# A change to a kernel

A Trainium2 kernel in raw Bass. Each change is traced through the code before it is run; then its result is given, and at the end why.

## The inputs

From the reference program:

~~~python
D_MODEL = 1024
BATCH = 1
SEQ = 256
DEPTH = 1
MLA_HEADS = 8
MLA_Q_RANK = 384
MLA_KV_RANK = 256
MLA_NOPE_DIM = 128
MLA_ROPE_DIM = 64
MLA_V_DIM = D_MODEL // MLA_HEADS
ROPE_THETA = 10000.0
Q_BLOCK = 128
DIL_GROUPS = ((128, 1), (512, 4), (2048, 16))
DIL_HEADS = 8
DIL_HEAD_DIM = D_MODEL // DIL_HEADS
N_DIL_HEADS = len(DIL_GROUPS) * DIL_HEADS
REL_BUCKETS = 32
REL_MAX_DIST = 1024
N_EXPERTS = 16
EC_CAPACITY_FACTOR = 2
D_FF_EXPERT = 2 * D_MODEL
N_BRANCHES = 2
NORM_EPS = 1e-6
NEG_INF = -1e30
COLS_DIL = len(DIL_GROUPS) * 3 * DIL_HEADS * DIL_HEAD_DIM
SPLIT_SIZES = (MLA_Q_RANK, MLA_KV_RANK, MLA_ROPE_DIM, COLS_DIL, N_BRANCHES * D_MODEL)
D_IN = sum(SPLIT_SIZES)
DEPTH_2 = 2
N_MIXERS = 2
N_SSD_LAYERS = (DEPTH_2 + N_MIXERS - 1) // N_MIXERS
N_LRU_LAYERS = DEPTH_2 // N_MIXERS
SSD_EXPAND = 2
SSD_D_INNER = SSD_EXPAND * D_MODEL
SSD_HEADDIM = 64
SSD_HEADS = SSD_D_INNER // SSD_HEADDIM
SSD_GROUPS = 4
SSD_HPG = SSD_HEADS // SSD_GROUPS
SSD_D_STATE = 128
def setup_inputs(seed=0):
    out = dict(first_inputs(seed))
    for name, value in second_inputs(seed + 1).items():
        if name != "x":
            out[name + "_2"] = value
    return out
def setup_inputs(seed=0):
    import zlib
    import numpy as np
    out = dict(_drawn_inputs(seed))
    spreads = {}
    factors = {'g_norm_mix': 6.433,
     'g_q_lat': 8.0,
     'g_kv_lat': 8.0,
     'g_norm_ffn': 3.61,
     'ssd_conv_b_2': 3.615,
     'lru_b_in_2': 2.698,
     'lru_conv_b_2': 2.911,
     'lru_b_gx_2': 26.328,
     'lru_b_ga_2': 46.653,
     'lru_b_out_2': 3.82,
     'ffn_conv_b_2': 4.27}
    for name, (base, spread) in spreads.items():
        noise = np.random.default_rng([zlib.crc32(name.encode()), seed]).standard_normal(out[name].shape)
        drawn = base * np.exp(spread * noise) if base else spread * noise
        out[name] = __import__('jax').numpy.asarray(drawn.astype(out[name].dtype))
    for name, factor in factors.items():
        out[name] = (out[name] * factor).astype(out[name].dtype)
    return out
~~~

## The kernel

This version passes the check below. Parts that the changes do not touch are left out, as marked.

~~~python
from contextlib import ExitStack
import concourse.bass as bass
from concourse import mybir
F32 = mybir.dt.float32
BF16 = mybir.dt.bfloat16
I32 = mybir.dt.int32
ALU = mybir.AluOpType
ACT = mybir.ActivationFunctionType
AX = mybir.AxisListType
P = 128
T = 256
TC = T // P
D = 1024
KD = D // P
EPS = 1e-6
NEG = -1e30
Q_RANK, KV_RANK = 384, 256
HEADS, NOPE, ROPE = 8, 128, 64
GROUPS = 3
N_EXP, CAP = 16, 32
COL_KV = Q_RANK
COL_DIL = Q_RANK + KV_RANK + ROPE
COL_GATE = COL_DIL + GROUPS * 3 * D
# ... lines 24 to 29 stand in the diff
PI_3 = TWO_PI - PI_1 - PI_2
ROUND = 12582912.0
# ... lines 32 to 49 left out
def column_map():
    at, pieces, tile = {}, [], 0
    for group in ROW_TILES:
        p = 0
        for name, rows in group:
# ... lines 55 to 64 left out
    return at, pieces, tile
COL, PIECES, N_TILES = column_map()
# ... lines 67 to 79 stand in the diff
LOOPED = ("ffn0", "ffn1")
def early_stream():
    out = ["ada"] * 4 + ["mla_in"] * 2 + ["gates", "uq", "uq", "ukv"] + ["gates"] * 3
# ... lines 83 to 87 left out
def ada_after(j):
    if j < 4:
        return 4 + j
    return 3 + j if 5 <= j <= 8 else None
class Stream:
    def __init__(self):
        self.pos, self.slots, self.need, self.frees, self.incs, self.first = {}, {}, {}, {}, {}, {}
        loads, last = [0] * RING_MOE, [-1] * RING_MOE
        def put(name, phys, p, dmas=1):
            for d in (self.pos, self.slots, self.need, self.frees, self.incs):
                d.setdefault(name, [])
            loads[phys] += dmas
            self.first.setdefault(name, p)
            self.pos[name].append(p)
            self.slots[name].append(phys)
            self.need[name].append(16 * loads[phys])
            self.frees[name].append(last[phys] + 1)
            self.incs[name].append(1)
            last[phys] = p
# ... lines 107 to 144 left out
def proj_done(sems, used, t):
# ... lines 146 to 148 left out
    return sems["pj_ps"], sum(not x[3] for x in A_TILES[:t + 1])
# ... lines 150 to 174 left out
        done += {"mix1": 1, "final": 0}.get(name, chunks)
    return out
# ... lines 177 to 184 stand in the diff
        "h2t_ps", "h2t_ready", "diag_ready", "selb_ps", "sel_ready", "gi_in", "gi_ps", "gi_ready",
        "comb_ready", "xg_ps", "xe_ev", "sg_done", "hd_done", "ht_ps", "ht_ev", "ye_a", "ye_b", "y_ps", "y_acc",
# ... lines 187 to 193 left out
def program(nc, A, out):
    with ExitStack() as ctx:
# ... lines 196 to 198 left out
        slot_in = [ctx.enter_context(nc.semaphore(f"slot_in{i}")) for i in range(RING_MOE)]
        used = ctx.enter_context(nc.semaphore("used"))
        arena = sb("arena", RING_MOE * SLOT + N_MISC)
        const = sb("const", N_CONST)
        cols = sb("cols", N_TILES * P)
        xT_ = sb("xT", KD * T)
        hT_ = sb("hT", KD * T)
# ... lines 206 to 208 left out
        tiny = sb("tiny", 720)
        zb = sb("zb", P, BF16)
        PS = ctx.enter_context(nc.psum_tensor("PS", [P, 8, 512], F32))
        def cst(name):
            a, n = CONST[name]
# ... lines 214 to 220 stand in the diff
        def slot(i, k, n, base=0):
            return arena[:, i * SLOT + base:i * SLOT + base + k * n].rearrange("p (k n) -> p k n", n=n)
        def view(tile, at, k, n):
            return tile[:, at:at + k * n].rearrange("p (k n) -> p k n", n=n)
        mod = tiny[:, 0:48]
        A1, A2, condT = tiny[:, 48:56], tiny[:, 56:64], tiny[:, 64:72]
# ... lines 227 to 233 stand in the diff
        lam_c, lam_a, lam_b, lam_d = (tiny[:, 656 + 16 * i:666 + 16 * i] for i in range(4))
        S4, S6, S8, MISC = 4 * SLOT, 6 * SLOT, 8 * SLOT, RING_MOE * SLOT
        KG = (T, 64, 16)
# ... lines 237 to 243 stand in the diff
        dq = [view(arena, S6 + 1536 * g, 2, T) for g in range(GROUPS)]
        dk = [view(arena, S6 + 1536 * g + 512, 2, T) for g in range(GROUPS)]
        dv = [view(arena, S6 + 1536 * g + 1024, 2, 256) for g in range(GROUPS)]
        prob = [view(arena, S8 + 1024 * i, 2, 512) for i in range(2)]
# ... lines 248 to 251 left out
        dist, delta = view(arena, S8 + 8 * T, 2, T), view(arena, S8 + 10 * T, 2, T)
        qhl = arena[:, S8 + 12 * T:S8 + 12 * T + 4]
        cq_raw, ckv_raw = view(arena, S8, 3, T), view(arena, S8 + 768, 2, T)
        kpe_raw, qpe_raw = arena[:, S8 + 1280:S8 + 1536], view(arena, S8 + 1536, 4, T)
# ... lines 256 to 263 stand in the diff
        cosT, sinT, ropet = (arena[:, MISC + 6368 + T * i:MISC + 6624 + T * i] for i in range(3))
        mtmp = [arena[:, MISC + 7136 + T * i:MISC + 7392 + T * i] for i in range(2)]
        wr = view(arena, MISC + 7648, 8, 32)
        lgT = arena[:, MISC + 7136:MISC + 7392]
# ... lines 268 to 294 left out
        def by_class(ap):
            return ap.rearrange(perm, l=16, a=4, r=4)
        def by_class_out(ap):
            return ap.rearrange("p (r a l) -> p r a l", l=16, a=4, r=4)
# ... lines 299 to 304 left out
        w_ada, w_in = krows(A["w_ada"][0]), krows(A["w_in"][0])
        w_uq, w_ukv, w_out = krows(A["w_uq"][0]), krows(A["w_ukv"][0]), krows(A["w_out"][0])
# ... lines 307 to 316 left out
        def row_piece(name, r0, tile, p, n):
            a = A[name]
            return rows[p:p + n, tile, :], bass.AP(a.tensor, a.offset + r0 * P, [[P, n], [1, P]])
        block = ctx.enter_context(nc.Block())
        @block.sync
        def _(sp):
            def load(name, j, dst, src):
                if ST.frees[name][j]:
                    sp.wait_ge(used, ST.frees[name][j])
                sp.dma_start(dst, src).then_inc(slot_in[ST.slots[name][j]], 16)
            def at(name, j, k, n, base=0):
                return slot(ST.slots[name][j], k, n, base)
            def load_ada(j):
                g, jj = j // 4, j % 4
                load("ada", j, at("ada", j, 2, 2048), w_ada[:, 2 * jj:2 * jj + 2, 2048 * g:2048 * g + 2048])
            def load_gates(j):
                load("gates", j, at("gates", j, 8, 512), w_in[:, :, COL_GATE + 512 * j:COL_GATE + 512 * j + 512])
            def load_dil(j):
                for half in range(2):
                    q, i = (2 * j + half) // 9, (2 * j + half) % 9
                    panel = 3 * (i // 2) + i % 2 if i < 6 else 3 * (i - 6) + 2
                    c = COL_DIL + panel * D + 256 * q
# ... lines 339 to 346 stand in the diff
            small(alog, bass.AP(A["ssd_a_log_2"].tensor, 0, [[0, P], [1, SSD_H]]))
            for hh in range(2):
                with nc.allow_non_contiguous_dma(reason="16 values a partition"):
                    sp.dma_start(dskip[64 * hh:64 * hh + 64, :],
                                  bass.AP(A["ssd_d_2"].tensor, hh, [[0, 64], [2, 16]])
# ... lines 352 to 371 stand in the diff
                    src = (w_gate, w_up)[j // 4][:, bass.ds(e, 1), 2 * (j % 4):2 * (j % 4) + 2, :].rearrange("p o k n -> p (o k) n")
                    dst = slot(si, 2, 2048)
                else:
# ... lines 375 to 387 stand in the diff
                expert_panel(0, q, q)
            with sp.Fori(0, 5) as i:
                for v in range(36):
                    sp.wait_ge(used, 36 * i + p0 + v + 1)
                    expert_panel(3 * i + (9 + v) // 12, (9 + v) % 12, v % RING_MOE)
            for q in range(N_PANELS - 3, N_PANELS):
                sp.wait_ge(used, p0 + q - RING_MOE + 1)
# ... lines 395 to 402 left out
            def ffn_stream(name, layer):
                up, down = krows(A["ffn_w_up_2"][layer]), krows(A["ffn_w_down_2"][layer])
                q0 = ST.first[name]
                def part(i, j):
# ... lines 407 to 410 left out
                    else:
                        sp.dma_start(slot(TAIL_SLOT[j], 4, D), down[:, bass.ds(4 * b - 4, 4), :]).then_inc(slot_in[TAIL_SLOT[j]], 16)
                for j in (0, 1, 3, 4, 5):
                    if ST.frees[name][j]:
                        sp.wait_ge(used, ST.frees[name][j])
                    part(0, j)
                with sp.Fori(1, 4) as i:
                    for j in range(6):
                        sp.wait_ge(used, q0 + 6 * i + j - 5)
                        part(i, j)
                sp.wait_ge(used, q0 + 19)
                sp.dma_start(slot(TAIL_SLOT[0], 4, D), down[:, 28:32, :]).then_inc(slot_in[TAIL_SLOT[0]], 16)
# ... lines 423 to 427 left out
            sp.dma_start(slot(g, NL, P, NL * P), lru_ga).then_inc(slot_in[g], 16)
# ... lines 429 to 432 left out
            for c in range(TC):
                sp.wait_ge(s["out_ev"], 4 * c + 4)
                sp.dma_start(out[0, c * P:(c + 1) * P, :], xout[:, c, :]).then_inc(s["out_stored"], 16)
            sp.wait_ge(s["out_stored"], 16 * TC)
# ... lines 437 to 447 left out
                    pool.wait_ge(s["x_new"], 32)
                    pool.memset(pads[:, :, 0:3], 0.0).then_inc(s["pads_zero"], 1)
# ... lines 450 to 463 stand in the diff
                    ins = act.activation(cols[:, P * t:P * t + n], PS[:, b, P * (t % 4):P * (t % 4) + n], ACT.Copy)
                ins.then_inc(s["cols_ready"], 1)
            act.wait_ge(s["rows_t"], 1)
            cols_copy(0, [0])
            act.wait_ge(s["cols_ready"], 1)
            act.activation(condT, cols[:, COL["c"]:COL["c"] + 8], ACT.Silu).then_inc(s["cond_ready"], 1)
            for b in range(4):
                act.wait_ge(s["x_t"], b + 1)
                act.activation(xT_[:, 512 * b:512 * b + 512], PS[:, 2 + b, :], ACT.Copy).then_inc(s["x_ready"], 1)
            def squares(name, src, ready, dst=sq, bias_col=None):
                for p in range((NORM[name][1] + 1) // 2):
# ... lines 475 to 480 left out
                    else:
                        for u in range(n):
                            c = bias_col + 2 * p + u
                            ins = act.activation(dst[:, 2 * p + u, :], src(p, n)[:, u, :], ACT.Square,
                                                 bias=cols[:, c:c + 1])
                    ins.then_inc(s["sq_ready"], 1)
            def root(name):
                i, _, width, _ = NORM[name]
                act.wait_ge(s["ss_ps"], i + 1)
                if i:
                    act.wait_ge(s["rstd_ready"], i)
                act.activation(stdt[:, :], PS[:, norm_bank(name), 0:T], ACT.Sqrt, bias=eps,
                               scale=1.0 / width).then_inc(s["std_ready"], 1)
            def norm_act(name, src, ready, first=(), bias_col=None):
                for sem, v in first:
                    act.wait_ge(s[sem], v)
                act.wait_ge(s["ss_ps"], NORM[name][0])
# ... lines 498 to 505 left out
            act.wait_ge(s["rope_ready"], 2)
            act.activation(sinT, ropet, ACT.Sin).then_inc(s["rope_ready"], 1)
            act.activation(cosT, half_turn, ACT.Sin).then_inc(s["rope_ready"], 1)
            def ada_row(g):
                act.wait_ge(used, ST.pos["ada"][4 * g + 3] + 1)
                act.activation(arow, PS[:, 7 if g else 6, :], ACT.Copy).then_inc(s["ada_row"], 1)
# ... lines 512 to 520 stand in the diff
            act.wait_ge(s["pos_done"], 1)
            act.wait_ge(s["rope_ready"], 4)
            for t in range(3):
                evac(t, cq_raw[:, t, :])
# ... lines 525 to 531 stand in the diff
            root("lat_q")
            evac(7, gaT[:, 1, :])
# ... lines 534 to 543 stand in the diff
            for h in range(HEADS):
                evac(22 + h, kn[:, h, :])
            for i in range(4):
# ... lines 547 to 552 stand in the diff
                if 2 <= a < 8:
                    act.wait_ge(s["pt_ps"], a - 1)
                for c in range(TC):
                    src = PS[:, 2 * (a % 2), T * c:T * c + T] if a < 8 else prob[a % 2][:, c, :]
                    act.activation(prob[a % 2][:, c, 0:w], src, ACT.Exp,
                                   bias=nmx[:, a % 2, c:c + 1], scale=MLA_SCALE if a < 8 else 1.0,
                                   accum_out=den[:, a % 2, c:c + 1]).then_inc(s["p_exp"], 1)
            def pt_copy(a):
# ... lines 561 to 563 left out
                if a < 8:
                    act.activation(probT[a % 2][:, 0:512], PS[:, 2 * (a % 2) + 1, :], ACT.Copy).then_inc(s["pt_ev"], 1)
                else:
                    for b in range(2):
                        act.activation(probT[a % 2][:, 512 * b:512 * b + 512], PS[:, 2 * (a % 2) + b, :],
                                       ACT.Copy).then_inc(s["pt_ev"], 1)
            for a in range(HEADS + 2):
# ... lines 571 to 575 left out
                if a >= 2:
                    act.wait_ge(s["o_ps"], a - 1)
                    act.activation(oaT[:, a - 2, :], PS[:, 2 * (a % 2) + 1, 0:T], ACT.Copy).then_inc(s["o_ev"], 1)
            act.wait_ge(s["pj_ev"], DIL_0)
# ... lines 580 to 609 left out
            for k in range(KD):
                act.wait_ge(s["h2_part"], k // 2 + 1)
                act.activation(hT[:, k, :], hT[:, k, :], ACT.Identity, bias=mod[:, 24 + k:25 + k],
                               scale=A2[:, k:k + 1]).then_inc(s["h_ready"], 1)
# ... lines 614 to 698 left out
            for t in range(NL):
                act.wait_ge(*tile_done(s, used, "ly_ps", ["lru_in"], t))
                c = COL["lru_b_in_2"] + t
                act.activation(yb[:, t, :], PS[:, t % 4, 0:T], ACT.Gelu_apprx_tanh,
                               bias=cols[:, c:c + 1]).then_inc(s["ly_ready"], 1)
            for t in range(NL, 2 * NL):
# ... lines 705 to 708 left out
                act.activation(pads[:, t % 4, 3:3 + T], PS[:, t % 4, 0:T], ACT.Identity,
                               bias=cols[:, c:c + 1]).then_inc(s["ly_ready"], 1)
            for h in range(NL):
                act.wait_ge(*tile_done(s, used, "lg_gate_ps", ["lru_g"], h))
                for half, (dst, b) in enumerate(((gx, "lru_b_gx_2"), (ga, "lru_b_ga_2"))):
                    act.activation(dst[:, h, :], PS[:, h % 4, T * half:T * half + T], ACT.Sigmoid,
                                   bias=cols[:, COL[b] + h:COL[b] + h + 1]).then_inc(s["lsig"], 1)
# ... lines 716 to 735 left out
        def _(pe):
            def arrived(name, j):
                pe.wait_ge(slot_in[ST.slots[name][j]], ST.need[name][j])
            def tile(dst, pairs, last_sem=None, inc=1, norm=None):
# ... lines 740 to 745 left out
                if last_sem is not None:
                    mm.then_inc(last_sem, inc)
                return mm
            def square_sum(name, src):
                _, chunks, _, _ = NORM[name]
                for k in range(chunks):
                    if k % 2 == 0:
                        pe.wait_ge(s["sq_ready"], PIECE0[name] + k // 2 + 1)
                    mm = pe.matmul(PS[:, norm_bank(name), 0:T], ones, src[:, k, :], start=(k == 0),
                                   stop=(k == chunks - 1))
                mm.then_inc(s["ss_ps"], 1)
            def norm_pe(name):
                pe.wait_ge(s["std_ready"], NORM[name][0])
                square_sum(name, sq)
            def rows_turn(b, tiles):
                for t in tiles:
                    n = used_rows(t)
                    mm = pe.transpose(PS[:, b, P * (t % 4):P * (t % 4) + n], rows[0:n, t, :], ident[0:n, 0:n])
                mm.then_inc(s["rows_t"], 1)
            pe.wait_ge(s["const_loaded"], 16)
            pe.wait_ge(s["early_loaded"], 16 * EARLY)
# ... lines 767 to 775 left out
            def ada_rows(j):
                g, jj = j // 4, j % 4
                arrived("ada", j)
                if jj == 0 and g:
                    pe.wait_ge(s["mod_ready"], 2 if g == 1 else 3)
# ... lines 781 to 788 left out
            def ada_turn(g):
                pe.wait_ge(s["ada_row"], g + 1)
                for n in range(4):
                    mm = pe.transpose(PS[:, 7, P * n:P * n + P], arow[:, P * n:P * n + P], ident)
# ... lines 793 to 798 stand in the diff
            def proj(t, dst, pairs, each=None):
# ... lines 800 to 802 left out
                if t >= 3:
                    pe.wait_ge(s["pj_ev"], t - 2)
                dsts = dst if isinstance(dst, list) else [dst]
# ... lines 806 to 812 stand in the diff
                else:
                    mm.then_inc(s["pj_ps"], 1)
            def pbank(t, n=T):
                return PS[:, 4 + t % 3, 0:n]
# ... lines 817 to 835 stand in the diff
            pe.wait_ge(s["mod_ready"], 1)
            for k in range(2):
                pe.wait_ge(s["sq_ready"], PIECE0["lat_kv"] + 1)
                mm = pe.matmul(PS[:, 7, 0:T], ones, sq[:, 4 + k, :], start=(k == 0), stop=(k == 1))
# ... lines 840 to 848 stand in the diff
                w = slot(ST.slots["uq"][j], 3, 768)
# ... lines 850 to 855 left out
            def turn_rope(r):
                pe.wait_ge(s["pj_ev"], 10 + 6 * ((r - 1) // 2) + 4 + (r - 1) % 2 + 1)
                pe.wait_ge(s["rope_tmp"], r - 1)
                pe.matmul(PS[:, r % 2, 0:T], rot, qpe_raw[:, r - 1, :], start=True, stop=True
                          ).then_inc(s["rot_ps"], 1)
            pe.wait_ge(s["h_ready"], 1 + 5)
            w = slot(ST.slots["ukv"][0], 2, 2048)
            for t in range(22, 34):
                if t < 30:
                    proj(t, pbank(t), [(w[:, k, T * (t - 22):T * (t - 22) + P], ckvn[:, k, :]) for k in range(2)])
                else:
                    c, g = (t - 30) // 2, (t - 30) % 2
# ... lines 868 to 879 stand in the diff
                r = slice(64 * (a % 2), 64 * (a % 2) + 64)
                for c in range(TC):
                    q, dst = slice(P * c, P * c + P), PS[:, 2 * (a % 2), T * c:T * c + T]
# ... lines 883 to 900 left out
            pe.wait_ge(s["rope_out"], 5)
            pe.wait_ge(s["rope_tmp"], 5)
            pe.wait_ge(s["pj_ev"], 34)
            pe.wait_ge(s["cols_ready"], 3)
            pe.wait_ge(s["std_ready"], 3)
# ... lines 906 to 1287 left out
        def _(dve):
# ... lines 1289 to 1293 left out
            def ts(o, i, a, b, f, g=None):
                if g is None:
                    return dve.tensor_scalar(o, i, a, None, f)
                return dve.tensor_scalar(o, i, a, b, f, g)
# ... lines 1298 to 1301 left out
            def rms(name):
                i = NORM[name][0]
                dve.wait_ge(s["std_ready"], i + 1)
                dve.reciprocal(rstd[:, :], stdt[:, :]).then_inc(s["rstd_ready"], 1)
                dve.wait_ge(s["rstd_ready"], i + 1)
            pc = "pos_chain"
            dve.wait_ge(s["const_loaded"], 16)
# ... lines 1309 to 1315 left out
            ts(ropet, ang, PI_LIM, -PI_LIM, ALU.min, ALU.max).then_inc(s["rope_ready"], 1)
# ... lines 1317 to 1319 left out
            ts(half_turn, half_turn, PI_LIM, -PI_LIM, ALU.min, ALU.max).then_inc(s["rope_ready"], 1)
# ... lines 1321 to 1337 left out
            tt(sq, xT, rstd[:, :].rearrange("p (o t) -> p o t", o=1).broadcast_to([P, KD, T]),
               ALU.mult).then_inc(s["h_ready"], 1)
# ... lines 1340 to 1346 stand in the diff
                    dve.tensor_copy(bucket[r, c, T:T + 64], bucket[r, c, P * c + 64 * half:P * c + 64 * half + 64])
                link(pc, stt(fold_tmp, dmask[:, c, T + P:512], 0.0, bucket[:, c, P * c:P * c + P], ALU.is_equal,
                             ALU.mult))
# ... lines 1350 to 1372 stand in the diff
                        else:
                            ins = ts(o, hot, value, None, ALU.mult)
                    at += KG[g]
# ... lines 1376 to 1385 stand in the diff
                for h in range(h0, h0 + 4):
                    ins = tt(bias[h][:, :, T + 64:T + P], bias[h][:, :, T:T + 64], dmask[:, :, T + 64:T + P], ALU.add)
                link("bias_fold", ins)
# ... lines 1389 to 1395 stand in the diff
                b0 = COL["b_ada"] + 16 * g
                tt(mod[:, 16 * g:16 * g + 16].rearrange("p (q n) -> p q n", n=4), src,
                   cols[:, b0:b0 + 16].rearrange("p (q n) -> p q n", n=4), ALU.add).then_inc(s["mod_ready"], 1)
            def gain(dst, g, at, done):
                dve.wait_ge(s["mod_ready"], done)
                stt(dst, mod[:, at:at + 8], 1.0, cols[:, COL[g]:COL[g] + 8], ALU.add, ALU.mult
                    ).then_inc(s["mod_ready"], 1)
# ... lines 1403 to 1408 stand in the diff
                for sem, v in wait:
                    dve.wait_ge(s[sem], v)
                rms(name)
                for k in range(chunks):
                    stt(dst(k), src(k), gain(k), rstd[:, :], ALU.mult, ALU.mult).then_inc(s["h_ready"], 1)
            for n in range(6):
                bias_add(n)
            def rope(r, raw, dst):
                dve.wait_ge(s["rot_ps"], r + 1)
                if r == 0:
                    dve.wait_ge(s["rope_ready"], 4)
                tt(ropet, PS[:, r % 2, 0:T], sinT, ALU.mult).then_inc(s["rope_tmp"], 1)
                link("mix_tmp", tt(dst, raw, cosT, ALU.mult))
                dve.wait_ge(s["rope_tmp"], r + 1)
                tt(dst, dst, ropet, ALU.add).then_inc(s["rope_out"], 1)
                dve.wait_ge(s["rope_out"], r + 1)
# ... lines 1425 to 1435 left out
            def max_part(a):
                p = prob[a % 2]
                dve.wait_ge(s["s_ps"], a + 1)
                if a < 8:
                    dve.tensor_reduce(mx[:, a % 2, :], PS[:, 2 * (a % 2), :].rearrange("p (c t) -> p c t", t=T), AX.X,
                                      ALU.max).then_inc(s["s_read"], 1)
                    dve.wait_ge(s["s_read"], a + 1)
                    ts(nmx[:, a % 2, :], mx[:, a % 2, :], -MLA_SCALE, None, ALU.mult).then_inc(s["nmx_ready"], 1)
# ... lines 1444 to 1447 left out
                ins.then_inc(s["s_read"], 1)
                dve.wait_ge(s["s_read"], a + 1)
                link("max_chain", dve.tensor_reduce(mx[:, a % 2, :], p, AX.X, ALU.max))
                ts(nmx[:, a % 2, :], mx[:, a % 2, :], -1.0, None, ALU.mult).then_inc(s["nmx_ready"], 1)
# ... lines 1452 to 1459 left out
            for a in range(HEADS + 1):
                if a:
                    norm_part(a - 1)
                if a < HEADS:
# ... lines 1464 to 1470 stand in the diff
            dve.wait_ge(s["g_ready"], 2)
            tt(oaT, oaT, gaT, ALU.mult).then_inc(s["oa_gated"], 1)
            dve.wait_ge(s["oa_gated"], 1)
            def mix(a):
# ... lines 1475 to 1477 left out
                    dve.wait_ge(s["mix_ready"], h - 1)
                tt(tmp, PS[:, 2 * (a % 2), 0:T], gbT[:, h, :], ALU.mult).then_inc(s["o_read"], 1)
# ... lines 1480 to 1486 stand in the diff
                max_part(a0 + 1)
                norm_part(a0)
                norm_part(a0 + 1)
                if q < 2:
                    for n in range(step, step + 6):
                        bias_add(n)
                    modulation(q + 1)
# ... lines 1494 to 1500 stand in the diff
                    gain(A2, "g_norm_ffn", 32, 4)
                    bias_fold(4)
            for k in range(KD):
                dve.wait_ge(s["x1_ps"], k // 2 + 1)
                stt(xT[:, k, :], PS[:, 4 + k // 2, T * (k % 2):T * (k % 2) + T], mod[:, 16 + k:17 + k], xT[:, k, :],
                    ALU.mult, ALU.add).then_inc(s["x_new"], 1)
            dve.wait_ge(s["h_ready"], NORM["ffn1"][3])
            rms("ffn1")
            both = rstd[:, :].rearrange("p (o t) -> p o t", o=1).broadcast_to([P, 2, T])
            for p in range(4):
                dve.wait_ge(s["x_new"], 2 * p + 2)
                tt(hT[:, 2 * p:2 * p + 2, :], xT[:, 2 * p:2 * p + 2, :], both, ALU.mult).then_inc(s["h2_part"], 1)
# ... lines 1513 to 1515 left out
            ts(rmx, rrec, -1.0, None, ALU.mult).then_inc(s["nrmx_ready"], 1)
# ... lines 1517 to 1540 left out
            ts(sel[:, 0, :], PS[:, 1, :], token, None, ALU.is_equal).then_inc(s["sel_ready"], 1)
            ts(sel[:, 1, :], PS[:, 1, :], -128.0, token, ALU.add, ALU.is_equal).then_inc(s["sel_ready"], 1)
# ... lines 1543 to 1724 left out
            for h0 in range(0, NL, LRU_GROUP):
                for h in range(h0, h0 + LRU_GROUP):
# ... lines 1727 to 1729 left out
                    stt(lt[:, h, :], ga[:, h, :], 1.0, lt[:, h, :], ALU.add, ALU.mult).then_inc(s["lb_chain"], 1)
                for h in range(h0, h0 + LRU_GROUP):
                    dve.wait_ge(s["lb_sqrt"], h + 1)
                    link("mix_tmp", tt(gx[:, h, :], gx[:, h, :], lt[:, h, :], ALU.mult))
                    dve.tensor_tensor_scan(ga[:, h, :], la[:, h, :], gx[:, h, :], 0.0, ALU.mult,
                                           ALU.add).then_inc(s["lh_ready"], 1)
# ... lines 1736 to 1743 left out
def shape_constants():
    import numpy as np
    c = np.zeros((P, N_CONST), np.float32)
    r = np.arange(P)
    def put(name, v):
        a, n = CONST[name]
        c[:, a:a + n] = v
    put("ident", np.eye(P))
    put("tri", r[:, None] <= r[None, :])
    put("ones", 1.0)
    put("after", r[:, None] > r[None, :])
    m = np.zeros((P, P), np.float32)
    for j in range(P):
        if j % 64 < 32:
            m[j + 32, j] = -1.0
        else:
            m[j - 32, j] = 1.0
    put("rot", m)
    put("iota", np.arange(T)[None, :])
    f = np.float32(10000.0) ** (-np.arange(0, 64, 2, dtype=np.float32) / np.float32(64))
# ... lines 1764 to 1769 stand in the diff
    mask = np.full((P, 2, 512), NEG, np.float32)
    for ch in range(2):
        q = 128 * ch + r
        near = np.abs(token[None, :] - token[q][:, None]) <= 64
        mask[:, ch, 0:T][near] = 0.0
# ... lines 1775 to 1781 stand in the diff
        "ssd_dt_bias_2", "ssd_a_log_2", "ssd_d_2", "ssd_norm_2", "ssd_w_out_2", "lru_w_in_2", "lru_b_in_2",
        "lru_conv_w_2", "lru_conv_b_2", "lru_w_gx_2", "lru_b_gx_2", "lru_w_ga_2", "lru_b_ga_2", "lru_lambda_2",
        "lru_w_out_2", "lru_b_out_2", "ffn_w_up_2", "ffn_conv_w_2", "ffn_conv_b_2", "ffn_w_down_2"]
def kernel(**inputs):
# ... lines 1786 to 1791 left out
    def give(name, a):
        a = _np.ascontiguousarray(a)
        arrays[f"in_{name}_dram"] = a
# ... lines 1795 to 1801 stand in the diff
    r = _run(nc, [arrays], core_ids=[0])
    return r.results[0]["out_0_dram"]
~~~

## The check

Each version is built for the chip and then run in the instruction-level simulator with its race detector on. The run must end, and the outputs must be finite and agree with the reference within bounds. A version can fail by a data race, a semaphore race, a deadlock, NaN or inf, wrong values, a read of memory that it has not written, or a refusal by the build. The simulator fills memory that was never written with NaN and refuses most reads of bytes that still belong to an earlier tile. The race detector takes semaphore waits and drains, with what follows from them, as order. Queue order serves between TensorE's matmuls and transposes, except in the row-tile case below; on another engine it does not order a compute instruction's write after an earlier compute instruction's read, whatever the distance. It also counts as data races, when nothing orders them, two engines on one PSUM bank and 32-partition quadrant, reads included; two matmuls from different row tiles of one tiling mode into one bank and quadrant; and two Pool instructions in which different Q7 cores both read or both write the same 16 partitions, the cores being counted from each operand's start partition. A wait on an engine's compute instruction covers its earlier compute instructions. Most reads of SBUF or PSUM bytes last written under another tensor's name are refused, padding included.

## Change 1, to the kernel above

~~~diff
--- before.py
+++ after.py
@@ -24,6 +24,8 @@
 MLA_SCALE = (NOPE + ROPE) ** -0.5
 DIL_SCALE = 128.0 ** -0.5
 BUCKETS = 32
+BUCKET_IDS = [b for b in range(BUCKETS) if b != BUCKETS // 2]
+N_BUCKETS = len(BUCKET_IDS)
 BUCKET_STARTS = (15, 27, 50, 91, 166, 305, 559)
 TWO_PI = 6.283185307179586
 PI_1, PI_2 = 6.28125, 0.0019350051879882812
@@ -67,13 +69,13 @@
 EARLY = len(ROW_TILES[0])
 CONST = {"ident": (0, 128), "tri": (128, 128), "ones": (256, 128), "after": (384, 128),
          "rot": (512, 128), "iota": (640, 256), "freq": (896, 1), "eps": (897, 1), "token": (898, 1),
-         "same_expert": (899, 16)}
-N_CONST = 915
+         "same_expert": (899, 16), "bucket_row": (915, 1)}
+N_CONST = 916
 RING_A, RING_MOE, RING_TAIL = 4, 9, 6
 SLOT = 4096
 MOE_SLOT = (4, 5, 1, 2, 6, 7, 8, 3, 0)
 TAIL_SLOT = (2, 3, 0, 4, 5, 1)
-N_MISC = 8690
+N_MISC = 8688
 N_PANELS = 12 * N_EXP
 TAIL = [("ssd_z", 4), ("ssd_dt", 1), ("ssd_x", 6), ("ssd_out", 4), ("ffn0", 25), ("lru_in", 5),
         ("lru_g", 1), ("lru_out", 3), ("ffn1", 25)]
@@ -177,8 +179,8 @@
 NORM = norm_list()
 SEMS = ["x_loaded", "pos_loaded", "bias_in", "const_loaded", "early_loaded", "small_loaded", "router_in",
         "rows_t", "cols_ready", "x_t", "x_ready", "cond_ready", "ada_row", "ada_col", "mod_ready",
-        "pos_chain", "rope_ready", "pos_done", "bias_hot", "bias_dve", "bias_fold", "sq_ready", "ss_ps",
-        "std_ready", "rstd_ready", "h_ready", "h1_ready", "pj_ps", "pj_ev", "rot_ps", "rope_tmp", "rope_out",
+        "pos_chain", "rope_ready", "pos_done", "bias_hot", "bias_dve", "bias_fold", "near_ready", "far_t", "far_bt", "far_ps", "far_hot", "far_out", "far_ready", "sq_ready", "ss_ps",
+        "std_ready", "rstd_ready", "h_ready", "h1_act", "h1_dve", "pj_ps", "pj_ev", "rot_ps", "rope_tmp", "rope_out",
         "s_ps", "s_read", "max_chain", "nmx_ready", "p_exp", "rden_ready", "p_norm", "pt_ps", "pt_ev",
         "o_ps", "o_ev", "o_read", "g_ready", "oa_gated", "mix_tmp", "mix_ready", "x1_ps", "x_new", "h2_part",
         "wr_zero", "lgt_ps", "lgt_ev", "lg_ps", "rt_chain", "nrmx_ready", "lg_exp", "aff_ready", "aft_ps",
@@ -214,7 +216,8 @@
             return const[:, a:a + n]
         ident, ones, tri, after, rot = (cst(n) for n in ("ident", "ones", "tri", "after", "rot"))
         tri_ones = const[:, 128:384]
-        iota, freq, eps, token, same_expert = (cst(n) for n in ("iota", "freq", "eps", "token", "same_expert"))
+        iota, freq, eps, token, same_expert, bucket_row = (
+            cst(n) for n in ("iota", "freq", "eps", "token", "same_expert", "bucket_row"))
         sq_, oa_ = so_[:, 0:KD * T], so_[:, KD * T:2 * KD * T]
         xT, hT, sq, oaT = (t.rearrange("p (k t) -> p k t", t=T) for t in (xT_[:, :], hT_[:, :], sq_, oa_))
         mixT = sq
@@ -227,7 +230,7 @@
         mx, nmx, den, rden = (view(tiny, 80 + 8 * i, 2, 2) for i in range(4))
         rmx, rsum, rrec = tiny[:, 112:114], tiny[:, 114:116], tiny[:, 116:118]
         lg, aff = (view(tiny, 128 + 32 * i, 2, 16) for i in range(2))
-        entry = [tiny[:, 192 + 32 * u:192 + 32 * u + GROUPS * HEADS] for u in range(2)]
+        table4 = tiny[:, 192:200]
         dskip = tiny[:, 256:272]
         dtb, alog = tiny[:, 272:304], tiny[:, 304:336]
         dt_, da, dts, dtz, dtw = (view(tiny, 336 + 64 * i, 2, 32) for i in range(5))
@@ -237,7 +240,7 @@
         KC = sum(KG)
         bias = [view(arena, S4 + 1024 * h, 2, 512) for h in range(HEADS)]
         xtok = view(arena, S6, 2, D)
-        rows = view(arena, S6 + 4096, N_TILES, P)
+        rows = view(arena, MISC, N_TILES, P)
         qn, kn = view(arena, S6, 8, T), view(arena, S6 + 2048, 8, T)
         qpe, kpe = view(arena, S6 + 4096, 4, T), arena[:, S6 + 5120:S6 + 5376]
         gaT = view(arena, S6 + 5376, 8, T)
@@ -256,8 +259,14 @@
         cqn, ckvn = view(arena, S8 + 2560, 3, T), view(arena, S8 + 3328, 2, T)
         vm = view(sq_, 0, 2, D)
         gbT = view(arena, MISC, 8, T)
-        bucket, *onehot = (view(arena, MISC + 2048 + 2 * KC * i, 2, KC) for i in range(3))
-        fold_tmp = arena[:, MISC + 2048 + 4 * KC:MISC + 2048 + 4 * KC + P]
+        bucket = view(arena, MISC + 2048, 2, KC)
+        onehot = [view(arena, MISC + 2720 + 640 * i, 2, T + 64) for i in range(2)]
+        fold_tmp = arena[:, MISC + 3360:MISC + 3360 + P]
+        spread = arena[0:16, S4 + 7 * 1024:S4 + 7 * 1024 + 512]
+        far_hot = view(arena, MISC + 1024, 4, T)
+        far_bucket = arena[0:16, MISC + 7904:MISC + 8160]
+        far_bias = arena[:, MISC + 8160:MISC + 8416]
+        far = far_bias.rearrange("p (c j h) -> p c h j", c=TC, h=HEADS)
         table = arena[:, MISC + 4064:MISC + 4832]
         dmask = view(arena, MISC + 4832, 2, 512)
         arow = arena[:, MISC + 5856:MISC + 6368]
@@ -339,8 +348,15 @@
                     load("dil", j, at("dil", j, 8, 256, 2048 * half), w_in[:, :, c:c + 256])
             def small(dst, src):
                 sp.dma_start(dst, src).then_inc(s["small_loaded"], 16)
+            sp.dma_start(const[:, :], A["shape_const"]).then_inc(s["const_loaded"], 16)
+            for piece in PIECES[:EARLY]:
+                sp.dma_start(*row_piece(*piece)).then_inc(s["early_loaded"], 16)
             for j in range(4):
                 load_ada(j)
+            load("mla_in", 0, at("mla_in", 0, 8, Q_RANK), w_in[:, :, 0:Q_RANK])
+            load("mla_in", 1, at("mla_in", 1, 8, 320), w_in[:, :, COL_KV:COL_DIL])
+            load_gates(0)
+            load("uq", 0, at("uq", 0, 3, 768), w_uq[:, :, 0:768])
             for piece in PIECES[EARLY:]:
                 small(*row_piece(*piece))
             small(dtb, bass.AP(A["ssd_dt_bias_2"].tensor, 0, [[0, P], [1, SSD_H]]))
@@ -352,20 +368,10 @@
                                   ).then_inc(s["small_loaded"], 16)
             with nc.allow_non_contiguous_dma(reason="16 values a row"):
                 sp.dma_start(wr[:, :, 0:N_EXP], w_router).then_inc(s["router_in"], 16)
-            load("mla_in", 0, at("mla_in", 0, 8, Q_RANK), w_in[:, :, 0:Q_RANK])
-            load("mla_in", 1, at("mla_in", 1, 8, 320), w_in[:, :, COL_KV:COL_DIL])
-            load_gates(0)
-            for j in range(2):
-                load("uq", j, at("uq", j, 3, 768), w_uq[:, :, 768 * j:768 * j + 768])
+            load("uq", 1, at("uq", 1, 3, 768), w_uq[:, :, 768:1536])
             load("ukv", 0, at("ukv", 0, 2, 2048), w_ukv[:, :, :])
             for j in range(1, 4):
                 load_gates(j)
-            for j in range(18):
-                load_dil(j)
-                if ada_after(j) is not None:
-                    load_ada(ada_after(j))
-            for j in range(2):
-                load("out", j, at("out", j, 4, D), w_out[:, 4 * j:4 * j + 4, :])
             def expert_panel(e, j, r):
                 si = MOE_SLOT[r]
                 if j < 8:
@@ -375,13 +381,22 @@
                     src = w_down[:, bass.ds(4 * e + j - 8, 1), :, :].rearrange("p o k n -> p (o k) n")
                     dst = slot(si, 4, D)
                 sp.dma_start(dst, src).then_inc(slot_in[si], 16)
+            for j in range(18):
+                load_dil(j)
+                if ada_after(j) is not None:
+                    load_ada(ada_after(j))
+                if j == 13:
+                    sp.wait_ge(s["s_read"], 12)
+                    expert_panel(0, 0, 0)
+            for j in range(2):
+                load("out", j, at("out", j, 4, D), w_out[:, 4 * j:4 * j + 4, :])
             p0 = ST.first["moe"]
-            for q in range(RING_MOE):
+            for q in range(1, RING_MOE):
                 phys = MOE_SLOT[q]
                 if phys < RING_A:
                     sp.wait_ge(used, ST.moe_frees[q])
-                elif phys < 6:
-                    sp.wait_ge(s["s_read"], 12 + 4 * (phys - 4))
+                elif phys == 5:
+                    sp.wait_ge(s["s_read"], 16)
                 else:
                     sp.wait_ge(s["o_ps"], 16)
                     sp.wait_ge(s["oa_gated"], 1)
@@ -450,14 +465,15 @@
         @block.scalar
         def _(act):
             act.dma_start(posi, bass.AP(A["positions"].tensor, 0, [[0, P], [1, T]])).then_inc(s["pos_loaded"], 16)
-            for piece in PIECES[:EARLY]:
-                act.dma_start(*row_piece(*piece)).then_inc(s["early_loaded"], 16)
-            act.dma_start(const[:, :], A["shape_const"]).then_inc(s["const_loaded"], 16)
             for c in range(TC):
                 act.dma_start(xtok[:, c, :], A["x"][0, c * P:(c + 1) * P, :]).then_inc(s["x_loaded"], 16)
             act.dma_start(dmask.rearrange("p a b -> p (a b)"), A["dil_mask"]).then_inc(s["bias_in"], 16)
             act.dma_start(table, bass.AP(A["rel_bias"].tensor, 0, [[0, P], [1, BUCKETS * GROUPS * HEADS]])
                           ).then_inc(s["bias_in"], 16)
+            act.dma_start(spread, A["spread"]).then_inc(s["bias_in"], 16)
+            for j in range(4):
+                act.dma_start(table4[32 * j:32 * j + 32, :],
+                              A["rel_bias"][:, 2 * HEADS:3 * HEADS]).then_inc(s["bias_in"], 16)
             def cols_copy(b, tiles):
                 for t in tiles:
                     n = used_rows(t)
@@ -512,9 +528,9 @@
             ada_row(0)
             act.wait_ge(s["mod_ready"], 2)
             act.wait_ge(s["h_ready"], 1)
-            for k in range(KD):
+            for k in range(0, KD, 2):
                 act.activation(by_class_out(hT[:, k, :]), by_class(sq[:, k, :]), ACT.Identity,
-                               bias=mod[:, k:k + 1], scale=A1[:, k:k + 1]).then_inc(s["h1_ready"], 1)
+                               bias=mod[:, k:k + 1], scale=A1[:, k:k + 1]).then_inc(s["h1_act"], 1)
             def evac(t, dst, n=T):
                 act.wait_ge(*proj_done(s, used, t))
                 act.activation(dst, PS[:, 4 + t % 3, 0:n], ACT.Copy).then_inc(s["pj_ev"], 1)
@@ -525,7 +541,12 @@
             for t in range(3, 5):
                 evac(t, ckv_raw[:, t - 3, :])
             evac(5, kpe_raw)
-            act.wait_ge(s["h1_ready"], 8)
+            act.wait_ge(s["far_out"], 4)
+            act.activation(far_bias.rearrange("p (i j h) -> p j i h", j=4, h=HEADS),
+                           PS[:, 0:4, 0:64].rearrange("p j (i h) -> p j i h", h=HEADS), ACT.Copy
+                           ).then_inc(s["far_ready"], 1)
+            act.wait_ge(s["h1_act"], 4)
+            act.wait_ge(s["h1_dve"], 4)
             squares("lat_q", lambda p, n: cq_raw[:, 2 * p:2 * p + n, :], lambda p: ("pj_ev", min(3, 2 * p + 2)))
             squares("lat_kv", lambda p, n: ckv_raw, lambda p: ("pj_ev", 5), sq[:, 4:6, :])
             evac(6, gaT[:, 0, :])
@@ -534,10 +555,6 @@
             root("lat_kv")
             evac(8, gaT[:, 2, :])
             evac(9, gaT[:, 3, :])
-            act.wait_ge(s["rows_t"], 2)
-            cols_copy(1, range(1, 4))
-            act.wait_ge(s["rows_t"], 3)
-            cols_copy(2, range(4, N_TILES))
             for t in range(12):
                 j, u = t // 6, t % 6
                 evac(10 + t, qn[:, 4 * j + u, :] if u < 4 else qpe_raw[:, 2 * j + u - 4, :])
@@ -547,6 +564,10 @@
                 evac(30 + i, vm[:, i // 2, 512 * (i % 2):512 * (i % 2) + 512], 512)
             for i in range(4):
                 evac(34 + i, gaT[:, 4 + i, :])
+            act.wait_ge(s["rows_t"], 2)
+            cols_copy(2, range(1, 4))
+            act.wait_ge(s["rows_t"], 3)
+            cols_copy(3, range(4, N_TILES))
             def exps(a):
                 w = T if a < 8 else 512
                 act.wait_ge(s["nmx_ready"], a + 1)
@@ -793,6 +814,11 @@
                 mm.then_inc(s["ada_col"], 1)
             pe.wait_ge(s["cond_ready"], 1)
             for j in range(4):
+                if j == 3:
+                    pe.wait_ge(s["near_ready"], 1)
+                    for c in range(TC):
+                        mm = pe.transpose(PS[0:16, 2, P * c:P * c + P], bucket[:, c, T + 64:KC], ident)
+                    mm.then_inc(s["far_t"], 1)
                 ada_rows(j)
             pe.wait_ge(s["std_ready"], 1)
             ada_turn(0)
@@ -806,7 +832,7 @@
                 n = len(pairs) // len(dsts)
                 for i, (l, r) in enumerate(pairs):
                     if each:
-                        pe.wait_ge(s[each], i + 1)
+                        pe.wait_ge(s[each[i % 2]], i // 2 + 1)
                     mm = pe.matmul(dsts[i // n], l, r, start=(i % n == 0), stop=(i % n == n - 1))
                 if is_last:
                     mm.then_inc(used, ST.incs[name][j])
@@ -817,19 +843,36 @@
             w = slot(ST.slots["mla_in"][0], 8, Q_RANK)
             for t in range(3):
                 proj(t, pbank(t), [(w[:, k, P * t:P * t + P], hT[:, k, :]) for k in range(KD)],
-                     None if t else "h1_ready")
+                     None if t else ("h1_act", "h1_dve"))
+                if t == 0:
+                    pe.wait_ge(s["far_bt"], 1)
+                    pe.wait_ge(s["cols_ready"], 1)
+                    for m in range(4):
+                        mm = pe.matmul(PS[:, m // 2, T * (m % 2):T * (m % 2) + T],
+                                       spread[:, P * m:P * m + P], far_bucket, start=True, stop=True)
+                        if m % 2:
+                            mm.then_inc(s["far_ps"], 1)
             w = slot(ST.slots["mla_in"][1], 8, 320)
             for t in range(3, 5):
                 proj(t, pbank(t), [(w[:, k, P * (t - 3):P * (t - 3) + P], hT[:, k, :]) for k in range(KD)])
             proj(5, [PS[64 * r:64 * r + 64, 6, 0:T] for r in range(2)],
                  [(w[:, k, 256:320], hT[:, k, :]) for r in range(2) for k in range(KD)])
+            pe.wait_ge(s["far_hot"], 2)
+            for i in range(2 * 4):
+                for j in range(4):
+                    r = slice(32 * j, 32 * j + 32)
+                    mm = pe.matmul(PS[:, j, HEADS * i:HEADS * i + HEADS],
+                                   far_hot[r, i % 4, P * (i // 4):P * (i // 4) + P], table4[r, :],
+                                   start=True, stop=True)
+                    if i == 7:
+                        mm.then_inc(s["far_out"], 1)
             def gate_tile(t):
                 i = t - 6 if t < 10 else t - 30
                 w = slot(ST.slots["gates"][i // 4], 8, 512)
                 proj(t, pbank(t), [(w[:, k, P * (i % 4):P * (i % 4) + P], hT[:, k, :]) for k in range(KD)])
             gate_tile(6)
             pe.wait_ge(s["pj_ev"], 6)
-            pe.wait_ge(s["cols_ready"], 1)
+            pe.wait_ge(s["far_ready"], 1)
             pe.matmul(PS[:, 0, 0:T], rot, kpe_raw, start=True, stop=True).then_inc(s["rot_ps"], 1)
             square_sum("lat_q", sq)
             gate_tile(7)
@@ -840,9 +883,6 @@
             mm.then_inc(s["ss_ps"], 1)
             gate_tile(8)
             gate_tile(9)
-            pe.wait_ge(s["small_loaded"], 16 * (len(PIECES) - EARLY + 4))
-            rows_turn(1, range(1, 4))
-            rows_turn(2, range(4, N_TILES))
             pe.wait_ge(s["h_ready"], 1 + 3)
             for t in range(10, 22):
                 j, u = (t - 10) // 6, (t - 10) % 6
@@ -868,12 +908,15 @@
                     proj(t, pbank(t, 512),
                          [(ckvn[:, k, P * c:P * c + P],
                            w[:, k, :].rearrange("p (h c) -> p h c", c=T)[:, 4 * g:4 * g + 4, P:T]) for k in range(2)])
-                if t == 23:
-                    pe.wait_ge(s["cols_ready"], 2)
                 if t in (24, 26, 28, 30):
                     turn_rope((t - 24) // 2 + 1)
             for t in range(34, 38):
                 gate_tile(t)
+                if t == 34:
+                    pe.wait_ge(s["small_loaded"], 16 * (len(PIECES) - EARLY + 4))
+                    rows_turn(2, range(1, 4))
+                    pe.wait_ge(s["std_ready"], 2)
+                    rows_turn(3, range(4, N_TILES))
             def mla_scores(a):
                 if a >= 2:
                     pe.wait_ge(s["p_exp"], 2 * a - 2)
@@ -1340,7 +1383,7 @@
             for start in BUCKET_STARTS:
                 link(pc, stt(near, dist, float(start), near, ALU.is_ge, ALU.add))
             dve.memset(tiny[:, 118:119], 0.0).then_inc(s["pos_done"], 1)
-            dve.wait_ge(s["bias_in"], 32)
+            dve.wait_ge(s["bias_in"], 112)
             for c in range(TC):
                 for half in range(2):
                     r = slice(64 * half, 64 * half + 64)
@@ -1350,23 +1393,24 @@
                 link(pc, dve.tensor_reduce(bucket[:, c, T + 64:KC], fold_tmp.rearrange("p (b j) -> p j b", j=16),
                                            AX.X, ALU.add))
             def bias_hot(n):
-                b = n % BUCKETS
-                dve.tensor_copy(entry[n % 2], table[:, b * (GROUPS * HEADS):(b + 1) * (GROUPS * HEADS)])
-                ts(onehot[n % 2], bucket, iota[:, b:b + 1], None, ALU.is_equal).then_inc(s["bias_hot"], 1)
+                b = BUCKET_IDS[n % N_BUCKETS]
+                ts(onehot[n % 2], bucket[:, :, 0:T + 64], iota[:, b:b + 1], None, ALU.is_equal
+                   ).then_inc(s["bias_hot"], 1)
             def bias_add(n, part=None):
-                h0, u = 4 * (n // BUCKETS), n % 2
+                h0, u, b = 4 * (n // N_BUCKETS), n % 2, BUCKET_IDS[n % N_BUCKETS]
                 if part != 1:
                     dve.wait_ge(s["bias_dve"], n)
-                    if n < 2 * BUCKETS - 1:
+                    if n < 2 * N_BUCKETS - 1:
                         bias_hot(n + 1)
                     dve.wait_ge(s["bias_hot"], n + 1)
                 heads = range(h0, h0 + 4) if part is None else range(h0 + 2 * part, h0 + 2 * part + 2)
                 at = 0
-                for g in range(GROUPS):
+                for g in range(2):
                     for h in heads:
                         o, hot = bias[h][:, :, at:at + KG[g]], onehot[u][:, :, at:at + KG[g]]
-                        value = entry[u][:, g * HEADS + h:g * HEADS + h + 1]
-                        if n % BUCKETS:
+                        c = b * GROUPS * HEADS + g * HEADS + h
+                        value = table[:, c:c + 1]
+                        if n % N_BUCKETS:
                             ins = stt(o, hot, value, o, ALU.mult, ALU.add)
                         elif g == 0:
                             ins = stt(o, hot, value, dmask[:, :, 0:T], ALU.mult, ALU.add)
@@ -1376,10 +1420,11 @@
                 if part != 0:
                     ins.then_inc(s["bias_dve"], 1)
             def bias_fold(h0):
-                dve.wait_ge(s["bias_dve"], BUCKETS * (h0 // 4 + 1))
+                dve.wait_ge(s["bias_dve"], N_BUCKETS * (h0 // 4 + 1))
+                dve.wait_ge(s["far_ready"], 1)
                 for h in range(h0, h0 + 4):
                     for c in range(TC):
-                        third = bias[h][:, c, T + 64:KC].rearrange("p (o j) -> p o j", o=1).broadcast_to([P, 8, 16])
+                        third = far[:, c, h, :].rearrange("p (o j) -> p o j", o=1).broadcast_to([P, 8, 16])
                         ins = tt(bias[h][:, c, T + P:512].rearrange("p (b j) -> p b j", j=16),
                                  dmask[:, c, T + P:512].rearrange("p (b j) -> p b j", j=16), third, ALU.add)
                 link("bias_fold", ins)
@@ -1389,7 +1434,10 @@
                 for h in range(h0, h0 + 4):
                     ins = tt(bias[h][:, :, T:T + 64], bias[h][:, :, T:T + 64], dmask[:, :, T:T + 64], ALU.add)
                 link("bias_fold", ins)
+            dve.memset(tiny[:, 119:120], 0.0).then_inc(s["near_ready"], 1)
             bias_hot(0)
+            dve.wait_ge(s["far_t"], 1)
+            dve.tensor_copy(far_bucket, PS[0:16, 2, 0:T]).then_inc(s["far_bt"], 1)
             def modulation(g):
                 dve.wait_ge(s["ada_col"], g + 1)
                 src = PS[:, 7, :].rearrange("p (n q r) -> p q n r", n=4, r=32)[:, :, :, 0]
@@ -1403,6 +1451,14 @@
             dve.wait_ge(s["cols_ready"], 1)
             modulation(0)
             gain(A1, "g_norm_mix", 8, 1)
+            dve.wait_ge(s["mod_ready"], 2)
+            for k in range(1, KD, 2):
+                ts(by_class_out(hT[:, k, :]), by_class(sq[:, k, :]), A1[:, k:k + 1], mod[:, k:k + 1], ALU.mult,
+                   ALU.add).then_inc(s["h1_dve"], 1)
+            for i in range(2):
+                dve.wait_ge(s["far_ps"], i + 1)
+                ts(far_hot[:, 2 * i:2 * i + 2, :], PS[:, i, :].rearrange("p (m t) -> p m t", t=T), bucket_row, None,
+                   ALU.is_equal).then_inc(s["far_hot"], 1)
             def norm_dve(name, src, dst, gain, wait=()):
                 i, chunks, width, base = NORM[name]
                 dve.wait_ge(s["h_ready"], base)
@@ -1464,7 +1520,7 @@
                     bias_add(16 + a, 0)
                     max_part(a)
                     bias_add(16 + a, 1)
-            for n in range(24, BUCKETS):
+            for n in range(24, N_BUCKETS):
                 bias_add(n)
             bias_fold(0)
             dve.wait_ge(s["o_ev"], 8)
@@ -1480,7 +1536,7 @@
                 dve.wait_ge(s["o_read"], h + 1)
                 tt(by_time_out(mixT[:, h, :]), by_time(oaT[:, h, :]), by_time(tmp), ALU.add
                    ).then_inc(s["mix_ready"], 1)
-            step = BUCKETS
+            step = N_BUCKETS
             for q in range(4):
                 a0 = 8 + 2 * q
                 max_part(a0)
@@ -1494,7 +1550,7 @@
                 mix(a0)
                 mix(a0 + 1)
                 if q < 2:
-                    for n in range(step + 6, step + 16):
+                    for n in range(step + 6, step + 16 - q):
                         bias_add(n)
                     step += 16
                 if q == 1:
@@ -1764,6 +1820,7 @@
     put("freq", f.astype(np.float32)[r % 32][:, None])
     put("eps", EPS)
     put("token", r[:, None])
+    put("bucket_row", r[:, None] % 32)
     put("same_expert", r[:, None] % 32 == np.arange(16)[None, :])
     i = np.arange(T)
     token = 16 * (i % 16) + 4 * ((i % 64) // 16) + i // 64
@@ -1775,7 +1832,8 @@
         own = q
         mask[:, ch, T:T + P][(own[:, None] // 64) == (own[None, :] // 64)] = 0.0
         mask[:, ch, T + P:512][(own[:, None] // 16) == (own[None, :] // 16)] = 0.0
-    return c, mask.reshape(P, 1024)
+    spread = np.arange(16)[:, None] == 4 * (np.arange(512)[None, :] // P) + np.arange(512)[None, :] % P // 32
+    return c, mask.reshape(P, 1024), spread.astype(np.float32)
 _INS = ["x", "c", "positions", "w_ada", "b_ada", "g_norm_mix", "w_in", "g_q_lat", "g_kv_lat", "w_uq", "w_ukv",
         "rel_bias", "w_out", "g_norm_ffn", "w_router", "w_gate", "w_up", "w_down", "g_final", "norm_mix_pre_2",
         "norm_mix_post_2", "norm_ffn_pre_2", "norm_ffn_post_2", "ssd_w_in_2", "ssd_conv_w_2", "ssd_conv_b_2",
@@ -1795,7 +1853,7 @@
         args[name] = nc.dram_tensor(f"in_{name}_dram", a.shape, _mybir.dt.from_np(a.dtype), kind="ExternalInput").ap()
     for name in _INS:
         give(name, inputs[name])
-    for name, a in zip(("shape_const", "dil_mask"), shape_constants()):
+    for name, a in zip(("shape_const", "dil_mask", "spread"), shape_constants()):
         give(name, a)
     out = nc.dram_tensor("out_0_dram", (1, T, D), F32, kind="ExternalOutput").ap()
     program(nc, args, out)
~~~

### Trace

1. Hunks in order.
- Constants: `BUCKET_IDS` omits 16, `N_BUCKETS` = 31; `bucket_row` at column 915, `N_CONST` 916, `N_MISC` 8688.
- Semaphores: `near_ready`, `far_*` are new; `h1_ready` becomes `h1_act` and `h1_dve`.
- Views: `table4` at tiny 192:200; `rows` at MISC; `onehot` at 2720 and 3360, `fold_tmp` 3360, `spread` in `bias[7]`, `far_hot` 1024, `far_bucket` 7904, `far_bias` 8160.
- Sync queue: const and early rows first; panel 0 after dil 13.
- ACT queue: five more `bias_in` DMAs; hT even chunks; far copy; late `cols_copy` in banks 2 and 3.
- PE: transpose to bank 2, spread matmuls to banks 0 and 1, 32 row-tiled matmuls to banks 0..3; rows turned at t = 34.
- DVE: 31-bucket schedule, odd hT chunks, `far_hot`, fold from `far`.
- Host: `spread` array and `bucket_row`.

2. Does the MISC layout overlap? `rows_turn` places tile t at `P * (t % 4)`, and tiles 4..N_TILES-1 share one bank, so N_TILES is at most 8 and `rows` ends by 1024. `far_hot` is 1024..2048, `bucket` 2048..2720, `onehot` 2720..3360 and 3360..4000, `table` 4064. `fold_tmp` shares bytes with `onehot[1]`; its last read precedes DVE's `mod_ready` 2 wait, met by DVE's own later `gain`, before `bias_hot(1)`. `wr` ends at 7904, `far_bucket` at 8160, `far_bias` at 8416. Other owners of 7904..8416 would stand in lines 268 to 294, left out. Arena loses two columns and const gains one, so space shrinks.

3. Is `bias_in` 112 reachable? dmask, table, spread and four `table4` loads: 7 × 16 = 112. `rel_bias[:, 16:24]` is 32 rows by 8, matching table index b·24 + 16 + h. All four 32-row groups are written.

4. Can PE's wait on `near_ready` before `ada_rows(3)` deadlock? DVE needs `std_ready` 1 for `rms`, which needs `ss_ps` 1. PE's `std_ready` 1 wait already followed the ada loop, with no hidden line between the loop and it, so the square sum precedes the loop. DVE's other needs are DMAs and ACT work ahead of the ada row. No cycle.

5. Is bank 2 free for that transpose? ACT read it in the x copies, then issued Sqrt; DVE waited on `std_ready`, then `near_ready` reached PE. The chain orders the read. Output [16,128] at `P*c` fits 256 columns; `far_t` gates the DVE copy, `far_bt` gates PE's use of `far_bucket`.

6. Spread matmuls: K = 16, output 128 × 256, two per bank. Bank 0 held the first rows tile: `cols_ready` 1 covers it. Each sets start and nothing accumulates, so the cleared bits described in the Trainium skill's PSUM page do no harm. Value at partition p, piece m is bucket[t, 4m + p//32]. Equality with p % 32 makes the one-hot correctly.

7. Row tiles: j = 0..3 use partitions 32j and write only bank j. The skill forbids different row tiles in one bank at once. Could tile 1 in bank 1 meet the spread matmul from tile 0? PE waits `far_hot` 2, whose DVE work waited `far_ps` 2, so those matmuls finished and both banks were read. Bank 2 was read before `far_bt`; bank 3 before `std_ready`. Later users of these banks in the printed code follow `far_ready` 1.

8. Indices: i = 4c + m goes to PS[:, j, 8i + h]; ACT writes (i j h), offset 128c + 8(4m + j) + h. `far` reads (c, j16, h) with j16 = 4m + j. They agree. First i = 0, middle i = 5 (c 1, m 1), last i = 7 (c 1, m 3), four increments meet `far_out` 4.

9. hT split: ACT does k = 0,2,4,6, DVE 1,3,5,7. PE's `each[i % 2]`, `i // 2 + 1`: k 0 waits act 1, k 5 waits dve 3, k 7 dve 4. DVE's wait on `mod_ready` 2 comes from `gain`, after its sq write, and makes A1 visible. ACT rewrites sq only after both counts reach 4. DVE then waits `far_ps`, which PE gives after proj 0 alone. No cycle.

10. Bucket schedule: 16..23 inside MLA, 24..30 after; then 31..36, 37..46, 47..52, 53..61: the shown second half covers all 31. `bias_hot` stops at 61. `bias_fold(4)` waits 62. Is dropping id 16 sound? In this bidirectional scheme it would mean a positive offset of distance zero; the sign lines are left out, yet distance zero yields bucket 0. The fold fills 320..512 from `far` and the copied columns. `bias[7]` is first written long after DVE saw `far_ps` 2, so spread is no longer read.

11. Early panel 0 writes slot 4, `bias[0..3]`. `s_read` 12 covers heads a = 8..11, its only readers. Could sync stall? a = 11 belongs to quarter 1, halves 9..17, dil loads up to 8; even quarter 2 ends at load 13. ada 8..11 follow loads 5..8. All are issued before the wait.

12. Late cols: rows tiles are turned into bank 2 after `far_ready`, into bank 3 after `std_ready` 2. ACT copies after evac 37, and PE waits on `cols_ready` 3 before MLA. The removed `cols_ready` 2 wait protected bank 1 before `turn_rope(1)`; bank 1 no longer holds rows. Small DMAs total the pieces plus dtb, alog and two dskip, matching +4.

13. Does the latent norm need a later cols tile? `norm_dve` takes a `wait` list and its calls are in lines 1425 to 1435, left out. A `cols_ready` 2 there would hang, since PE needs the latent norms before tiles 10 and 22. c, b_ada and the small gains total 85 rows by their sizes, which fit in tile 0; `ROW_TILES` is left out, so this stays open.

14. gbT later covers rows and `far_hot`. ACT waited `rows_t` 3 and `far_out` 4 before any evacuation after 37, so an ACT write is ordered. `table4` replaces the retired `entry`, so tiny has no new overlap.

15. No printed line yields a fault. The riskiest access is the row-tiled writes to banks 0 to 3, closed by `pe.wait_ge(s["far_hot"], 2)` before them and `far_ready` after. Remaining risk is a hidden `cols_ready` wait or a hidden MISC owner. The forecast is a pass.

Verdict before the run: it passes the check (chance of passing: 77 in 100).

### Result

The version passed the check. It also gave the right result on a Trainium2 chip.

## Why change 1 passed

A near version failed with a data race:

~~~text
PsumBankConflict: PSUM bank conflict (core 0): PE WRITE(PS) and the earlier PE WRITE(PS) both use PSUM bank 2, partitions 0-31, and nothing orders them: the earlier instruction is PE instruction #124 and engine PE is only synchronized with PE instructions through #91. PSUM collision: two Tensor Engine matmuls from different row tiles (stationary operands at SBUF partitions 0 and 32, tiling mode 32x128) write the same PSUM bank quadrant (partitions 0-127 and 0-127) without ordering. The PE array runs different row tiles of one tiling mode concurrently; on trn2 this is NRT error 1004 (PSUM_COLLISION) at 4 or more fp32 columns per matmul and silently wrong sums at 1-2 columns.
[cut]
~~~

From that version to this one (the hunks that bear on the fault; 2 others are left out):

~~~diff
--- before.py
+++ after.py
@@ -542,4 +542,8 @@
                 evac(t, ckv_raw[:, t - 3, :])
             evac(5, kpe_raw)
+            act.wait_ge(s["far_out"], 4)
+            act.activation(far_bias.rearrange("p (i j h) -> p j i h", j=4, h=HEADS),
+                           PS[:, 0:4, 0:64].rearrange("p j (i h) -> p j i h", h=HEADS), ACT.Copy
+                           ).then_inc(s["far_ready"], 1)
             act.wait_ge(s["h1_act"], 4)
             act.wait_ge(s["h1_dve"], 4)
@@ -857,11 +859,12 @@
                  [(w[:, k, 256:320], hT[:, k, :]) for r in range(2) for k in range(KD)])
             pe.wait_ge(s["far_hot"], 2)
-            for c in range(TC):
-                for j in range(16):
-                    r = slice(32 * (j % 4), 32 * (j % 4) + 32)
-                    at = P * c + HEADS * j
-                    mm = pe.matmul(PS[:, 2, at:at + HEADS], far_hot[r, j // 4, P * c:P * c + P], table4[r, :],
+            for i in range(2 * 4):
+                for j in range(4):
+                    r = slice(32 * j, 32 * j + 32)
+                    mm = pe.matmul(PS[:, j, HEADS * i:HEADS * i + HEADS],
+                                   far_hot[r, i % 4, P * (i // 4):P * (i // 4) + P], table4[r, :],
                                    start=True, stop=True)
-            mm.then_inc(s["far_out"], 1)
+                    if i == 7:
+                        mm.then_inc(s["far_out"], 1)
             def gate_tile(t):
                 i = t - 6 if t < 10 else t - 30
@@ -870,5 +873,5 @@
             gate_tile(6)
             pe.wait_ge(s["pj_ev"], 6)
-            pe.wait_ge(s["cols_ready"], 1)
+            pe.wait_ge(s["far_ready"], 1)
             pe.matmul(PS[:, 0, 0:T], rot, kpe_raw, start=True, stop=True).then_inc(s["rot_ps"], 1)
             square_sum("lat_q", sq)
~~~

The most fragile place is the group of 32 small matmuls that look up the third group's bias. Their operands start at partitions 0, 32, 64 and 96, so they run in four row tiles, and the array can run different row tiles at once. The rule is in the PSUM page and in the message: two row tiles of one tiling mode must not write one bank and quadrant unordered.

Here `mm = pe.matmul(PS[:, j, HEADS * i:HEADS * i + HEADS],` ties row tile j to bank j. Within a bank only one row tile writes, and queue order serves there.

The near version wrote `PS[:, 2, at:at + HEADS]` with `r = slice(32 * (j % 4), 32 * (j % 4) + 32)`. Consecutive matmuls changed row tile inside bank 2. The message names exactly this: stationary operands at partitions 0 and 32, both writing bank 2, partitions 0-31, without order. Separate columns did not help. Each matmul writes 8 columns, in the range where the message gives NRT error 1004; no chip run of that version is shown.

Spreading over four banks brings banks 0, 1 and 3 into use. `pe.wait_ge(s["far_hot"], 2)` orders the spread matmuls and their reads first. `act.wait_ge(s["far_out"], 4)` precedes the copy out, and `pe.wait_ge(s["far_ready"], 1)` holds the `rot` matmul off bank 0.

The trace in hindsight. The forecast was right. Step 7 decided it: row tile j writes only bank j, with earlier users of the four banks ordered. Step 8 recounts well: i = 0..7 times j = 0..3 gives 32 matmuls, i == 7 gives four increments, and the copy lands at 128c + 8(4m + j) + h. Step 10's 62 bucket passes and step 3's 7 × 16 = 112 also hold.



Steps 2 and 13 rested on left-out lines, for other owners of the MISC columns and for the `wait` lists of the latent norms; step 10 worked without the sign lines, which are left out. The result settles these doubts for the checked inputs: no hang, no refused read and no wrong value appeared.

To carry over. When small-K matmuls are sliced from different 32-partition groups, check that no two row tiles of one tiling mode write one PSUM bank and quadrant without a wait or an explicit drain between them, since disjoint columns are not enough. Then check the waits against every earlier and later user of each bank added.
